# A change to a kernel

A Trainium2 kernel in Tile. Each change is traced through the code before it is run; then its result is given, and at the end why.

## The inputs

From the reference program:

~~~python
D_MODEL = 1024
BATCH = 1
SEQ = 256
DEPTH = 2
N_MIXERS = 4
HEAD_DIM = 64
N_HEADS_GROUP = D_MODEL // (N_MIXERS * HEAD_DIM)
GROUP_WIDTH = N_HEADS_GROUP * HEAD_DIM
MIX_WIDTH = N_MIXERS * GROUP_WIDTH
Q_BLK = 128
GRID_W = 64
NA_ROWS = 8
NA_COLS = 16
DIFF_QK_DIM = HEAD_DIM // 2
DIL_PATTERNS = ((128, 1), (512, 4), (2048, 16))
MLA_Q_RANK = D_MODEL // 4
MLA_KV_RANK = D_MODEL // 8
MLA_NOPE = HEAD_DIM
MLA_ROPE = HEAD_DIM // 2
MLA_V = HEAD_DIM
ROPE_THETA = 10000.0
T5_BUCKETS = 32
T5_MAX_DIST = 1024
T5_HEADS = 2 * N_HEADS_GROUP
D_FF = ((8 * D_MODEL + 3 * 256 - 1) // (3 * 256)) * 256
IN_WIDTH = 9 * GROUP_WIDTH + MLA_Q_RANK + MLA_KV_RANK + MLA_ROPE
EPS = 1e-6
SB_HEADS = D_MODEL // HEAD_DIM
SW_Q_HEADS = D_MODEL // HEAD_DIM
SW_KV_HEADS = max(1, SW_Q_HEADS // 8)
SW_GROUP = SW_Q_HEADS // SW_KV_HEADS
SW_IN = (SW_Q_HEADS + 2 * SW_KV_HEADS) * HEAD_DIM
WINDOW = 128
BLOCK = 128
ROPE_THETA_2 = 500000.0
ROT_DIM = HEAD_DIM // 4
N_MIXERS_2 = 2
def setup_inputs(seed=0):
    out = dict(first_inputs(seed))
    for name, value in second_inputs(seed + 1).items():
        if name != "x":
            out[name + "_2"] = value
    return out
def setup_inputs(seed=0):
    import zlib
    import numpy as np
    out = dict(_drawn_inputs(seed))
    spreads = {}
    factors = {'na_rpb': 3.742,
     'mla_q_norm': 8.0,
     'mla_kv_norm': 5.839,
     'norm_gains_2': 2.668,
     'sw_q_gain_2': 8.0,
     'sw_k_gain_2': 8.0,
     'sw_sinks_2': 125.171}
    for name, (base, spread) in spreads.items():
        noise = np.random.default_rng([zlib.crc32(name.encode()), seed]).standard_normal(out[name].shape)
        drawn = base * np.exp(spread * noise) if base else spread * noise
        out[name] = __import__('jax').numpy.asarray(drawn.astype(out[name].dtype))
    for name, factor in factors.items():
        out[name] = (out[name] * factor).astype(out[name].dtype)
    return out
~~~

## The kernel

This version passes the check below. Parts that the changes do not touch are left out, as marked.

~~~python
import math
from contextlib import ExitStack
import numpy as np
import concourse.bass as bass
import concourse.tile as tile
from concourse import mybir
from concourse._compat import with_exitstack
F32 = mybir.dt.float32
F32R = mybir.dt.float32r
BF16 = mybir.dt.bfloat16
I32 = mybir.dt.int32
AF = mybir.ActivationFunctionType
ALU = mybir.AluOpType
PSUM = bass.MemoryType.PSUM
D = 1024
S = 256
DEPTH = 2
NF = 22
DFF = NF * 128
EPS = 1e-6
NEG = -1e30
STAGES = 99
UNITS_PER_CHUNK = 2
def weight_units():
    units = []
    def add(key, name, idx, k0, nk, c0, nc):
        units.append((key, name, idx, k0, nk, c0, nc))
    def ffn(tag, gate, up, down):
        def dn(f):
            add((tag, "d", f), down[0], down[1], f, 1, 0, D)
# ... lines 31 to 42 left out
    def qkv(tag, name, idx, qc, kc, vc, parts="vqk"):
        for part in parts:
            if part == "v":
                for j in range(2):
                    add((tag, "v", j), name, idx, 4 * j, 4, vc, 256)
            else:
                c = qc if part == "q" else kc
                for j in range(2):
                    add((tag, part, j), name, idx, 0, 8, c + 128 * j, 128)
    for l in range(DEPTH):
        for j in range(4):
            add((("low", l), j), "w_in", (l,), 2 * j, 2, 2304, 416)
        for m, parts in ((1, "v"), (None, ""), (1, "qk"), (0, "vqk"), (2, "vqk")):
            if m is None:
                add((("uq", l), 0), "w_uq", (l,), 0, 2, 0, 384)
                add((("ukv", l), 0), "w_ukv", (l,), 0, 1, 0, 512)
            else:
                b = 768 * m
                qkv(("mix", l, m), "w_in", (l,), b, b + 256, b + 512, parts)
# ... lines 62 to 64 left out
    for i in range(DEPTH):
        n = "ffn_w_gate_up_2"
        ffn(("ffn2", i, 0), (n, (i, 0), 0), (n, (i, 0), DFF), ("ffn_w_down_2", (i, 0)))
        if i == 0:
            for g, parts in ((0, "v"), (1, "v"), (0, "qk"), (1, "qk"), (2, "vqk"), (3, "vqk")):
                qkv(("sb", g), "sb_w_in_2", (0,), 256 * g, D + 256 * g, 2 * D + 256 * g, parts)
            for k in range(8):
                add((("sbo",), k), "sb_w_out_2", (0,), k, 1, 0, D)
        else:
            for g in (4, 0, 1, 2, 3):
                for j in range(2):
# ... lines 76 to 80 left out
C_ID = 0
C_NA = C_ID + 128
C_SW = C_NA + 64
C_NU = C_SW + 384
C_RQ = C_NU + 128
C_RK = C_RQ + 64
C_IF = C_RK + 64
C_END = C_IF + 8
C_SB = C_END
C_LC = C_SB + 384
C_ALL = C_LC + 384
R_QG = 0
R_KG = 64
R_SI = 128
R_LA = 144
R_MQ = R_LA + 256
R_MK = R_MQ + 512
R_SU = R_MK + 256
R_END = R_SU + 128
# ... lines 100 to 127 left out
def t5_buckets():
    rel = np.arange(-255, 256)
    n = np.abs(rel)
    large = 8 + (np.log(np.maximum(n, 1) / 8) / math.log(128) * 8).astype(np.int64)
    return np.where(rel > 0, 16, 0) + np.where(n < 8, n, np.minimum(large, 15))
def two_pi_parts():
    parts, rest = [], 2 * math.pi
    for _ in range(4):
        m, e = math.frexp(rest)
        part = math.ldexp(math.floor(m * 256), e - 8)
        parts.append(part)
        rest -= part
    parts.append(float(np.float32(rest)))
    return parts
@with_exitstack
def kernel_body(ctx: ExitStack, tc: tile.TileContext, x_in, wst, gains, rows, pos, rpb, t5, cst_in, out):
    nc = tc.nc
    PE, ACT, DVE, POOL = nc.tensor, nc.scalar, nc.vector, nc.gpsimd
    pc = ctx.enter_context(tc.tile_pool(name="const", bufs=1))
    wk = ctx.enter_context(tc.tile_pool(name="work", bufs=2))
    pp = ctx.enter_context(tc.tile_pool(name="psum", bufs=4, space=PSUM))
    units = weight_units()
    chunks = []
    at = 0
    slot = []
# ... lines 153 to 161 left out
    raw = {}
    split = {}
    done = {"load": 0, "split": 0}
    held = [False]
    RAW_BUFS, W_BUFS, LIVE = 3, 7, 6
    def load_chunk(c):
        off, n = chunks[c]
        t = wk.tile([128, n], F32, name="raw", tag="raw", bufs=RAW_BUFS)
        nc.sync.dma_start(out=t, in_=wst[off:off + 128 * n].rearrange("(p n) -> p n", p=128))
        raw[c] = t
    def loads_to(c):
        while done["load"] <= min(c, len(chunks) - 1):
            load_chunk(done["load"])
            done["load"] += 1
    def split_piece(n, engine):
        ch, o, w = slot[n]
        loads_to(ch + RAW_BUFS - 1)
        hi = wk.tile([128, w], F32R, name="wh", tag="wh", bufs=W_BUFS)
        lo = wk.tile([128, w], F32R, name="wl", tag="wl", bufs=W_BUFS)
        src = raw[ch][:, o:o + w]
        ACT.activation(out=hi, in_=src, func=AF.Copy)
        engine.tensor_tensor(out=lo, in0=src, in1=hi.bitcast(F32), op=ALU.subtract)
        split[n] = (hi, lo)
        if n + 1 == len(slot) or slot[n + 1][0] != ch:
            del raw[ch]
    def ahead(n, engine=None):
        while done["split"] <= min(n, len(units) - 1):
            split_piece(done["split"], engine or DVE)
            done["split"] += 1
    def unit(key):
        n = index[key]
        ahead(n)
        return split[n]
    def pump(live=None, engine=None):
        while not held[0] and len(split) < (live or LIVE) and done["split"] < len(units):
            ahead(done["split"], engine)
    def free(key):
        del split[index[key]]
        pump()
    cst = pc.tile([128, C_END], F32, name="cst")
    row = pc.tile([128, R_END], F32, name="row")
    x = pc.tile([128, 2, D], F32, name="x")
    hh = pc.tile([128, 2, 8, 128], F32R, name="hh")
    hl = pc.tile([128, 2, 8, 128], F32R, name="hl")
    ident = cst[:, C_ID:C_ID + 128]
    zero = pc.tile([128, 1], F32, name="zero")
    mhalf = pc.tile([128, 8], F32, name="mhalf")
    maskb = pc.tile([128, 384], BF16, name="maskb")
    identb = pc.tile([128, 128], BF16, name="identb")
    bias_d = pc.tile([128, 4, 384], F32, name="bias_d")
    bias_c = pc.tile([128, 4, 384], F32, name="bias_c")
    lam = pc.tile([128, 2], F32, name="lam")
    rope = pc.tile([128, 2, 2, 8], F32, name="rope")
    def small(w, name):
        return wk.tile([128, w], F32, name=name, tag=name, bufs=3)
    def gbank(name):
        return pp.tile([128, 512], F32, name=name, tag="g", bufs=4)
    def dbank(name):
        return pp.tile([128, 512], F32, name=name, tag="d", bufs=4)
    def bc(ap, shape):
        return ap.to_broadcast(shape)
    def rsqrt_guess(v, w, div):
        h, y = small(8, "rh")[:, :w], small(8, "ry")[:, :w]
        POOL.tensor_tensor(out=y, in0=v, in1=mhalf[:, :w], op=ALU.pow)
        DVE.tensor_scalar(out=h, in0=v, scalar1=-0.5, scalar2=None, op0=ALU.mult)
        return y, h, div
    def rsqrt_step(y, h, div, w):
        t, z = small(8, "rt")[:, :w], small(8, "rz")[:, :w]
        f = div ** 0.5
        if w == 1:
            DVE.scalar_tensor_tensor(out=t, in0=y, scalar=h, in1=y, op0=ALU.mult, op1=ALU.mult)
        else:
            DVE.tensor_tensor(out=t, in0=y, in1=y, op=ALU.mult)
            DVE.tensor_tensor(out=t, in0=t, in1=h, op=ALU.mult)
        DVE.tensor_scalar(out=t, in0=t, scalar1=f, scalar2=1.5 * f, op0=ALU.mult, op1=ALU.add)
        DVE.tensor_tensor(out=z, in0=t, in1=y, op=ALU.mult)
        return z
    def rsqrt(v, w, div):
        return rsqrt_step(*rsqrt_guess(v, w, div), w)
    gain_t = {}
    gain_n = [0]
    def gains_to(n):
        while gain_n[0] <= min(n, 10):
            t = wk.tile([128, D], F32, name="gb", tag="gb", bufs=2)
            nc.sync.dma_start(out=t, in_=gains[gain_n[0]:gain_n[0] + 1, :].broadcast_to([128, D]))
            gain_t[gain_n[0]] = t
            gain_n[0] += 1
    def x_rstd(i):
        ss = small(2, "ss")
        for j in range(2):
            jk = wk.tile([128, 512], F32, name="junk", tag="t", bufs=3)
            ACT.activation(out=jk, in_=x[:, i, j * 512:(j + 1) * 512], func=AF.Square, accum_out=ss[:, j:j + 1])
        v = small(1, "sv")
        DVE.tensor_scalar(out=v, in0=ss[:, 0:1], scalar1=ss[:, 1:2], scalar2=EPS * D, op0=ALU.add, op1=ALU.add)
        return rsqrt(v, 1, D)
    xns = {}
    def norm_pre(n, i):
        r = x_rstd(i)
        for j in range(2):
            xn = wk.tile([128, 512], F32, name="xn", tag="p", bufs=3)
            sl = slice(j * 512, (j + 1) * 512)
            DVE.scalar_tensor_tensor(out=xn, in0=x[:, i, sl], scalar=r, in1=gain_t[n][:, sl], op0=ALU.mult, op1=ALU.mult)
            xns[i, j] = xn
        if i == 1:
            del gain_t[n]
            gains_to(n + 2)
    def norm_post(i):
        for j in range(2):
            xn = xns.pop((i, j))
            ps = gbank("tp")
            for k in range(4):
                PE.transpose(ps[:, k * 128:(k + 1) * 128], xn[:, k * 128:(k + 1) * 128], ident)
            hilo(ps, hh[:, i, 4 * j:4 * j + 4, :].rearrange("p k t -> p (k t)"),
                 hl[:, i, 4 * j:4 * j + 4, :].rearrange("p k t -> p (k t)"))
    def finish(i, banks, scale, nxt):
        for j in range(2):
            residual(i, j, banks[i][j], scale)
        if nxt == 4:
# ... lines 280 to 283 left out
            nxt = 5
        if nxt is not None:
            norm_pre(nxt, i)
        else:
            for j in range(2):
                sl = slice(j * 512, (j + 1) * 512)
                nc.sync.dma_start(out=out[0, i * 128:(i + 1) * 128, sl], in_=x[:, i, sl])
    def residual(i, j, ps, scale=None):
        sl = slice(j * 512, (j + 1) * 512)
        if scale is None:
            DVE.tensor_tensor(out=x[:, i, sl], in0=ps, in1=x[:, i, sl], op=ALU.add)
        else:
            DVE.scalar_tensor_tensor(out=x[:, i, sl], in0=ps, scalar=scale, in1=x[:, i, sl], op0=ALU.mult, op1=ALU.add)
    def mm3(ps, lh, ll, rh, rl, first, last):
        PE.matmul(ps, lhsT=lh, rhs=rh, start=first, stop=False)
        PE.matmul(ps, lhsT=ll, rhs=rh, start=False, stop=False)
        PE.matmul(ps, lhsT=lh, rhs=rl, start=False, stop=last)
    def gemm_a(key, ps):
        wh, wl = unit(key)
        for k in range(8):
            sl = slice(k * 128, (k + 1) * 128)
            mm3(ps, wh[:, sl], wl[:, sl], hh[:, :, k, :], hl[:, :, k, :], k == 0, k == 7)
            if k == 3:
                yield
        free(key)
        yield
    def gemm_b(keys, outs, n, nk, tiles=(0, 1)):
        for i in tiles:
            for u, key in enumerate(keys):
                wh, wl = unit(key)
                for kk in range(nk):
                    k = u * nk + kk
                    sl = slice(kk * n, (kk + 1) * n)
                    mm3(outs[i], hh[:, i, k, :], hl[:, i, k, :], wh[:, sl], wl[:, sl], k == 0, k == 7)
                if i == 1:
                    free(key)
                yield
    def rows_product(key, ah, al, banks, i, first=False, last=False, halves=(0, 1)):
        wh, wl = unit(key)
        tk = slice(i * 128, (i + 1) * 128)
        for j in halves:
            sl = slice(j * 512, (j + 1) * 512)
            mm3(banks[i][j], ah[:, tk], al[:, tk], wh[:, sl], wl[:, sl], first, last)
        if i == 1 and 1 in halves:
            free(key)
    SKEW = 5
    def rows_steps(keys, acts, scale, nxt):
        banks = [[dbank("o") for _ in range(2)] for _ in range(2)]
        n = len(keys)
        def ready(c):
            while acts(c) is None:
                yield "wait"
# ... lines 336 to 346 left out
        held[0] = True
# ... lines 348 to 351 left out
        held[0] = False
        pump(W_BUFS, POOL)
        held[0] = True
        for c in range(n - SKEW + 1, n - 2):
            rows_product(keys[c], *acts(c), banks, 1)
            if c == n - SKEW + 1:
                held[0] = False
                pump(W_BUFS, POOL)
                held[0] = True
        rows_product(keys[n - 2], *acts(n - 2), banks, 1, halves=(0,))
        rows_product(keys[n - 1], *acts(n - 1), banks, 1, last=True, halves=(0,))
        if nxt is not None:
            norm_post(0)
        rows_product(keys[n - 2], *acts(n - 2), banks, 1, halves=(1,))
        rows_product(keys[n - 1], *acts(n - 1), banks, 1, last=True, halves=(1,))
        finish(1, banks, scale, nxt)
        held[0] = False
        pump()
    def hilo(src, hi, lo):
        ACT.activation(out=hi, in_=src, func=AF.Copy)
        DVE.tensor_tensor(out=lo, in0=src, in1=hi.bitcast(F32), op=ALU.subtract)
    def act_tiles():
        return (wk.tile([128, 256], F32R, name="ah", tag="ah", bufs=8),
                wk.tile([128, 256], F32R, name="al", tag="al", bufs=8))
    def drain(gen):
        for _ in gen:
            pass
    def ffn(tag, scale, nxt):
        if tag == ("ffn", 0):
            load_hank(1)
        acts = {}
        heads = [gbank("gu") for _ in range(2)]
# ... lines 384 to 390 left out
        for i in range(2):
            sg = wk.tile([128, 256], F32, name="sg", tag="sg", bufs=2)
# ... lines 393 to 397 left out
        def steps(n):
            for _ in range(n):
                next(down, None)
        for f in range(2, NF):
            ps = gbank("gu")
            drain(gemm_a((tag, "g", f), ps[:, 0:256]))
            if f == 2:
                pt = gbank("aT")
                for i in range(2):
                    for g in range(2):
                        PE.transpose(pt[:, g * 256 + i * 128:g * 256 + (i + 1) * 128], sgs[i][:, g * 128:(g + 1) * 128], ident)
                for g in range(2):
                    acts[g] = act_tiles()
                    hilo(pt[:, g * 256:(g + 1) * 256], *acts[g])
            if f == 3:
                steps(2)
            if f == 12 and tag == ("ffn", 0):
                na_bias(1)
            drain(gemm_a((tag, "u", f), ps[:, 256:512]))
            sg = wk.tile([128, 256], F32, name="sg", tag="sg", bufs=2)
            ACT.activation(out=sg, in_=ps[:, 0:256], func=AF.Silu)
            DVE.tensor_tensor(out=sg, in0=ps[:, 256:512], in1=sg, op=ALU.mult)
            acts[f] = act_tiles()
            hilo(sg, *acts[f])
            if 3 <= f < NF - 1:
                steps(2)
                acts.pop(f - 4, None)
        drain(down)
    def pipeline(tasks, fill, rate, lag=1):
        n = len(tasks)
        fill.rate = rate
        for t in range(n + 2 * lag):
            if t < n:
                tasks[t][0]()
            fill()
            if 0 <= t - 2 * lag < n:
                tasks[t - 2 * lag][2]()
            fill()
            if 0 <= t - lag < n:
                tasks[t - lag][1]()
            fill()
    class Filler:
        def __init__(self, gen):
            self.gen = gen
            self.seen = set()
            self.credit = 0.0
            self.rate = 1.0
        def step(self):
            v = next(self.gen, "end")
            if v == "end":
                return None
            if v is not None:
                self.seen.add(v)
            return v != "wait"
        def __call__(self, n=None):
            self.credit = min(self.credit + (self.rate if n is None else n), 3.0)
            while self.credit >= 1.0:
                self.credit -= 1.0
                if not self.step():
                    break
        def until(self, mark):
            while mark not in self.seen:
                assert self.step() is not None, mark
    def softmax_rows(ps, widths, t, mn, p, sm, bias, start=None):
        for b, (sl, bb) in enumerate(zip(widths, bias)):
            DVE.tensor_tensor_reduce(out=t[:, sl], in0=ps[:, sl], in1=bb, scale=-1.0,
                                     scalar=1e30 if start is None else start,
                                     op0=ALU.add, op1=ALU.min, accum_out=mn[:, b:b + 1])
            ACT.activation(out=p[:, sl], in_=t[:, sl], func=AF.Exp, scale=-1.0, bias=mn[:, b:b + 1],
                           accum_out=sm[:, b:b + 1])
    HALVES = (slice(0, 256), slice(256, 512))
    def transposed_p(p, n):
        ps = gbank("pT")
        return ps
    na_t, hanks = {}, {}
    def load_hank(l):
        hanks[l] = []
        for h in range(4):
            t = wk.tile([128, 6, 64], F32, name="hank", tag="qk", bufs=6)
            for rl in range(2):
                nc.sync.dma_start(out=t[rl * 64:(rl + 1) * 64],
                                  in_=bass.AP(rpb.tensor, rpb.offset + ((l * 4 + h) * 15 + 5 - rl) * 127,
                                              [[1, 64], [127, 6], [1, 64]]))
            hanks[l].append(t)
    def na_bias(l):
        na_t[l] = []
        for h in range(4):
            t = wk.tile([128, 6, 64], F32, name="na", tag="na", bufs=4)
            DVE.tensor_tensor(out=t, in0=hanks[l][h][:, :, ::-1],
                              in1=cst[:, C_NA:C_NA + 64].unsqueeze(1).to_broadcast([128, 6, 64]), op=ALU.add)
            na_t[l].append(t)
    def first_attention(l, nxt):
        marks = {}
        vt, qt, kt = {}, {}, {}
        mix = {k: None for k in range(8)}
        def qkv_fill(m, scale):
            ps = dbank("v")
            yield from gemm_b([(("mix", l, m), "v", j) for j in range(2)], [ps[:, 0:256], ps[:, 256:512]], 256, 4)
            t = wk.tile([128, 2, 256], F32, name="v", tag="v", bufs=3)
            ACT.activation(out=t.rearrange("p a b -> p (a b)"), in_=ps, func=AF.Copy)
            vt[m] = t
            for part, store in (("q", qt), ("k", kt)):
                ps = dbank(part)
                for j in range(2):
                    yield from gemm_a((("mix", l, m), part, j), ps[:, j * 256:(j + 1) * 256])
                t = wk.tile([128, 2, 256], F32, name="qk", tag="qk", bufs=6)
                ACT.activation(out=t.rearrange("p a b -> p (a b)"), in_=ps, func=AF.Copy,
                               scale=scale if part == "q" else 1.0)
                store[m] = t
            yield ("qkv", m)
        def out_fill():
            while mix[2] is None:
                yield "wait"
            order = (6, 7, 2, 3, 0, 1, 4, 5)
            yield from rows_steps([(("wo", l), k) for k in order], lambda c: mix[order[c]], None, nxt)
            yield "out"
        def all_fill():
            yield from qkv_fill(1, 32.0 ** -0.5)
            yield from qkv_fill(0, 0.125)
            yield from qkv_fill(2, 0.125)
            yield from out_fill()
        fill = Filler(all_fill())
        lows = [(("low", l), j) for j in range(4)]
        cqh = wk.tile([128, 2, 3, 128], F32R, name="cqh", tag="cqh", bufs=1)
        cql = wk.tile([128, 2, 3, 128], F32R, name="cql", tag="cql", bufs=1)
        kcat, qcat, v3 = [], [], wk.tile([128, 2, 256], F32, name="v", tag="v", bufs=3)
        def low(i):
            ps = dbank("low")
            for u, key in enumerate(lows):
                wh, wl = unit(key)
                for kk in range(2):
                    k = 2 * u + kk
                    sl = slice(kk * 416, (kk + 1) * 416)
                    mm3(ps[:, 0:416], hh[:, i, k, :], hl[:, i, k, :], wh[:, sl], wl[:, sl], k == 0, k == 7)
                if i == 1:
                    free(key)
            ss = small(2, "ss")
            jk = wk.tile([128, 512], F32, name="junk", tag="t", bufs=3)
            ACT.activation(out=jk[:, 0:256], in_=ps[:, 0:256], func=AF.Square, accum_out=ss[:, 0:1])
            ACT.activation(out=jk[:, 256:384], in_=ps[:, 256:384], func=AF.Square, accum_out=ss[:, 1:2])
            v = small(2, "sw")
            DVE.tensor_scalar(out=v[:, 0:1], in0=ss[:, 0:1], scalar1=EPS * 256, scalar2=None, op0=ALU.add)
            DVE.tensor_scalar(out=v[:, 1:2], in0=ss[:, 1:2], scalar1=2.0, scalar2=EPS * 256, op0=ALU.mult, op1=ALU.add)
            r = rsqrt(v, 2, 256)
            c = wk.tile([128, 384], F32, name="cqn", tag="p", bufs=3)
            DVE.scalar_tensor_tensor(out=c[:, 0:256], in0=ps[:, 0:256], scalar=r[:, 0:1],
                                     in1=row[:, R_MQ + 256 * l:R_MQ + 256 * (l + 1)], op0=ALU.mult, op1=ALU.mult)
            DVE.scalar_tensor_tensor(out=c[:, 256:384], in0=ps[:, 256:384], scalar=r[:, 1:2],
                                     in1=row[:, R_MK + 128 * l:R_MK + 128 * (l + 1)], op0=ALU.mult, op1=ALU.mult)
            kc = wk.tile([128, 4, 96], F32, name="kcat", tag="cat", bufs=4)
            t = wk.tile([128, 2, 2, 16], F32, name="rt", tag="rt2", bufs=1)
# ... lines 549 to 552 left out
            def four(ap):
                return ap.unsqueeze(1).to_broadcast([128, 4, 16])
            POOL.tensor_tensor(out=kc[:, :, 64:80], in0=four(t[:, 0, 0, :]), in1=four(t[:, 1, 1, :]), op=ALU.subtract)
            POOL.tensor_tensor(out=kc[:, :, 80:96], in0=four(t[:, 0, 1, :]), in1=four(t[:, 1, 0, :]), op=ALU.add)
            kcat.append(kc)
            return c
        def low_t(i, c):
            ps = gbank("tp")
            for k in range(3):
                PE.transpose(ps[:, k * 128:(k + 1) * 128], c[:, k * 128:(k + 1) * 128], ident)
            hilo(ps[:, 0:384], cqh[:, i].rearrange("p k t -> p (k t)"), cql[:, i].rearrange("p k t -> p (k t)"))
        def up(i):
# ... lines 565 to 576 left out
            qc = wk.tile([128, 4, 96], F32, name="qcat", tag="cat", bufs=4)
            ACT.activation(out=qc[:, :, 0:64], in_=q3[:, :, 0:64], func=AF.Copy, scale=96.0 ** -0.5)
            t = wk.tile([128, 2, 4, 2, 16], F32, name="rtq", tag="rtq", bufs=1)
            for j in range(2):
                cs = cst[:, C_RQ + 32 * i + 16 * j:C_RQ + 32 * i + 16 * j + 16]
                cs = cs.unsqueeze(1).unsqueeze(1).to_broadcast([128, 4, 2, 16])
                DVE.tensor_tensor(out=t[:, j], in0=q3[:, :, 64:96].rearrange("p h (a b) -> p h a b", a=2), in1=cs, op=ALU.mult)
            POOL.tensor_tensor(out=qc[:, :, 64:80], in0=t[:, 0, :, 0, :], in1=t[:, 1, :, 1, :], op=ALU.subtract)
            POOL.tensor_tensor(out=qc[:, :, 80:96], in0=t[:, 0, :, 1, :], in1=t[:, 1, :, 0, :], op=ALU.add)
            k3 = p2.rearrange("p (h d) -> p h d", h=4)
            ACT.activation(out=kcat[i][:, :, 0:64], in_=k3[:, :, 0:64], func=AF.Copy)
            DVE.tensor_copy(out=v3[:, i].rearrange("p (h d) -> p h d", h=4), in_=k3[:, :, 64:128])
            qcat.append(qc)
        def cat_t(cat, store, hp):
            ps = gbank("tp")
            for h in range(2):
                for i in range(2):
                    o = (2 * h + i) * 128
                    PE.transpose(ps[0:96, o:o + 128], cat[i][:, 2 * hp + h, :], ident)
            t = wk.tile([128, 2, 256], F32, name="qk", tag="qk", bufs=6)
            ACT.activation(out=t[0:96].rearrange("p a b -> p (a b)"), in_=ps[0:96, :], func=AF.Copy)
            store[3, hp] = t
        c0 = low(0)
        fill(2)
        norm_post(1)
        pump()
        c1 = low(1)
        low_t(0, c0)
        fill(2)
        up(0)
        low_t(1, c1)
        fill(2)
        up(1)
        if l == 0:
            prepare_more()
        fill(3)
        for hp in range(2):
            cat_t(qcat, qt, hp)
            cat_t(kcat, kt, hp)
            fill(1)
        vt[3] = v3
        state = {}
        def scores(m, h, c=None):
            ps = gbank("s")
            for i in range(2):
                if m == 3:
                    q, k, pr = qt[3, h // 2][:, h % 2], kt[3, h // 2][:, h % 2], slice(0, 96)
                elif c is None:
                    q, k, pr = qt[m][:, h // 2], kt[m][:, h // 2], slice((h % 2) * 64, (h % 2) * 64 + 64)
                else:
                    o = (h % 2) * 64 + 32 * c
                    q, k, pr = qt[m][:, h // 2], kt[m][:, h // 2], slice(o, o + 32)
                PE.matmul(ps[:, i * 256:(i + 1) * 256], lhsT=q[pr, i * 128:(i + 1) * 128], rhs=k[pr, :], start=True, stop=True)
            p = wk.tile([128, 512], F32, name="p", tag="p", bufs=3)
            mn, sm, rc = small(2, "mn"), small(2, "sm"), small(2, "rc")
            if m == 3:
                DVE.tensor_reduce(out=mn, in_=ps.rearrange("p (a b) -> p a b", a=2), axis=mybir.AxisListType.X, op=ALU.max)
                DVE.tensor_scalar(out=mn, in0=mn, scalar1=-1.0, scalar2=None, op0=ALU.mult)
                for i in range(2):
                    ACT.activation(out=p[:, HALVES[i]], in_=ps[:, HALVES[i]], func=AF.Exp, bias=mn[:, i:i + 1],
                                   accum_out=sm[:, i:i + 1])
            else:
                t = wk.tile([128, 512], F32, name="t", tag="t", bufs=3)
                if m == 0:
                    ps4 = ps.rearrange("p (i a b) -> p i a b", i=2, a=4)
                    bias = [na_t[l][h][:, 2 - 2 * i:6 - 2 * i].rearrange("p a b -> p (a b)") for i in range(2)]
                else:
                    bt = bias_d if m == 1 else bias_c
                    bias = [bt[:, h, 128 - 128 * i:384 - 128 * i] for i in range(2)]
                softmax_rows(ps, HALVES, t, mn, p, sm, bias)
            DVE.reciprocal(out=rc, in_=sm)
            return p, rc
        def transposes(p, name):
            ps = gbank(name)
            for kk in range(2):
                for i in range(2):
                    o = (kk * 2 + i) * 128
                    PE.transpose(ps[:, o:o + 128], p[:, i * 256 + kk * 128:i * 256 + kk * 128 + 128], ident)
            pt = wk.tile([128, 512], F32, name="pt", tag="pt", bufs=2)
            ACT.activation(out=pt, in_=ps, func=AF.Copy)
            return pt
        def plain_head(m, h):
            base = {3: 6, 0: 0, 2: 4}[m]
            def s1():
                if m != 3:
                    fill.until(("qkv", m))
                p, rc = scores(m, h)
                for i in range(2):
                    DVE.tensor_scalar(out=p[:, HALVES[i]], in0=p[:, HALVES[i]], scalar1=rc[:, i:i + 1], scalar2=None, op0=ALU.mult)
                state[m, h] = p
            def s2():
                state[m, h] = transposes(state[m, h], "pT")
            def s3():
                pt = state.pop((m, h))
                if h % 2 == 0:
                    state[m, "o"] = gbank("o")
                ps = state[m, "o"]
                o = (h % 2) * 64
                for kk in range(2):
                    PE.matmul(ps[o:o + 64, 0:256], lhsT=vt[m][:, kk, h * 64:(h + 1) * 64], rhs=pt[:, kk * 256:(kk + 1) * 256],
                              start=kk == 0, stop=kk == 1)
                if h % 2 == 1:
                    a = act_tiles()
                    hilo(ps[:, 0:256], *a)
                    mix[base + h // 2] = a
            return s1, s2, s3
        def diff_head(h):
            def s1():
                fill.until(("qkv", 1))
                p0, r0 = scores(1, h, 0)
                for i in range(2):
                    DVE.tensor_scalar(out=p0[:, HALVES[i]], in0=p0[:, HALVES[i]], scalar1=r0[:, i:i + 1], scalar2=None, op0=ALU.mult)
                fill()
                p1, r1 = scores(1, h, 1)
                DVE.tensor_scalar(out=r1, in0=r1, scalar1=lam[:, l:l + 1], scalar2=-1.0, op0=ALU.mult, op1=ALU.mult)
                for i in range(2):
                    DVE.scalar_tensor_tensor(out=p0[:, HALVES[i]], in0=p1[:, HALVES[i]], scalar=r1[:, i:i + 1],
                                             in1=p0[:, HALVES[i]], op0=ALU.mult, op1=ALU.add)
                state[1, h] = p0
            def s2():
                state[1, h] = transposes(state[1, h], "pT")
            def s3():
                pt = state.pop((1, h))
                if h == 0:
                    state[1, "o"] = dbank("o1")
                ps = state[1, "o"]
                for i in range(2):
                    for kk in range(2):
                        PE.matmul(ps[:, i * 256 + h * 64:i * 256 + (h + 1) * 64],
                                  lhsT=pt[:, (kk * 2 + i) * 128:(kk * 2 + i + 1) * 128],
                                  rhs=vt[1][:, kk, h * 64:(h + 1) * 64], start=kk == 0, stop=kk == 1)
                if h == 3:
                    sq = wk.tile([128, 512], F32, name="sq", tag="t", bufs=3)
                    ACT.activation(out=sq, in_=ps, func=AF.Square)
                    ss = small(8, "ss8")
                    DVE.tensor_reduce(out=ss, in_=sq.rearrange("p (a d) -> p a d", d=64), axis=mybir.AxisListType.X, op=ALU.add)
                    DVE.tensor_scalar(out=ss, in0=ss, scalar1=EPS * 64, scalar2=None, op0=ALU.add)
                    r = rsqrt(ss, 8, 64)
                    on = wk.tile([128, 512], F32, name="on", tag="p", bufs=3)
                    on3 = on.rearrange("p (a d) -> p a d", d=64)
                    DVE.tensor_tensor(out=on3, in0=ps.rearrange("p (a d) -> p a d", d=64),
                                      in1=r.unsqueeze(2).to_broadcast([128, 8, 64]), op=ALU.mult)
                    POOL.tensor_tensor(out=on3, in0=on3, in1=row[:, R_SU + 64 * l:R_SU + 64 * (l + 1)].unsqueeze(1).to_broadcast([128, 8, 64]),
                                       op=ALU.mult)
                    state[1, "on"] = on
            return s1, s2, s3
        def diff_out():
            on = state.pop((1, "on"))
            ps = gbank("oT")
            for j in range(2):
                for i in range(2):
                    PE.transpose(ps[:, (j * 2 + i) * 128:(j * 2 + i + 1) * 128], on[:, i * 256 + j * 128:i * 256 + j * 128 + 128], ident)
            for j in range(2):
                a = act_tiles()
                hilo(ps[:, j * 256:(j + 1) * 256], *a)
                mix[2 + j] = a
        def nothing():
            pass
# ... lines 735 to 738 left out
        def s3b():
            s3()
            diff_out()
# ... lines 742 to 745 left out
    def stick(nxt):
# ... lines 747 to 749 left out
        def values(groups):
            ps = {g: dbank("v") for g in groups}
            for i in range(2):
                for g in groups:
                    yield from gemm_b([(("sb", g), "v", j) for j in range(2)], {i: ps[g][:, 256 * i:256 * i + 256]}, 256, 4, (i,))
                yield f"tile{i}"
            for g in groups:
                t = wk.tile([128, 2, 256], F32, name="v", tag="v", bufs=3)
                ACT.activation(out=t.rearrange("p a b -> p (a b)"), in_=ps[g], func=AF.Copy)
                vt[g] = t
        def group(g):
            if g not in vt:
                yield from values((g,))
            for part, store in (("q", qt), ("k", kt)):
                ps = dbank(part)
                for j in range(2):
                    yield from gemm_a((("sb", g), part, j), ps[:, j * 256:(j + 1) * 256])
                t = wk.tile([128, 2, 256], F32, name="qk", tag="qk", bufs=6)
                ACT.activation(out=t.rearrange("p a b -> p (a b)"), in_=ps, func=AF.Copy,
                               scale=0.125 if part == "q" else 1.0)
                store[g] = t
            yield ("qkv", g)
        def out_fill():
            yield from rows_steps([(("sbo",), k) for k in range(8)], lambda c: mix[c], None, nxt)
            yield "out"
        def all_fill():
            yield from values((0, 1))
            for g in range(4):
                yield from group(g)
            yield from out_fill()
# ... lines 780 to 784 left out
        def head(n):
# ... lines 786 to 788 left out
            def s1():
                fill.until(("qkv", g))
                q, k = qt[g][:, h // 2], kt[g][:, h // 2]
                ps = gbank("z")
                PE.matmul(ps[:, 0:384], lhsT=identb, rhs=maskb, start=True, stop=False)
                PE.matmul(ps[:, 0:256], lhsT=k[pr, 0:128], rhs=q[pr, :], start=False, stop=False)
                PE.matmul(ps[:, 256:384], lhsT=k[pr, 128:256], rhs=q[pr, 128:256], start=False, stop=True)
                a = wk.tile([128, 384], F32, name="az", tag="t", bufs=3)
                ACT.activation(out=a, in_=ps[:, 0:384], func=AF.Abs)
                ACT.activation(out=a, in_=a, func=AF.Exp, scale=-1.0)
                ACT.activation(out=a, in_=a, func=AF.Ln, bias=1.0)
                sp = wk.tile([128, 384], F32, name="sp", tag="p", bufs=3)
                DVE.scalar_tensor_tensor(out=sp, in0=ps[:, 0:384], scalar=0.0, in1=a, op0=ALU.max, op1=ALU.add)
                state[n] = (ps, sp)
            def s2():
                ps, sp = state[n]
                nu, no = cst[:, C_NU:C_NU + 128], cst[:, C_NU:C_NU + 1].to_broadcast([128, 128])
                PE.matmul(ps[:, 0:256], lhsT=nu, rhs=sp[:, 0:256], start=False, stop=False, skip_group_check=True)
                PE.matmul(ps[:, 128:256], lhsT=no, rhs=sp[:, 256:384], start=False, stop=False, skip_group_check=True)
                PE.matmul(ps[:, 256:384], lhsT=nu, rhs=sp[:, 256:384], start=False, stop=True, skip_group_check=True)
                w = wk.tile([128, 384], F32, name="w", tag="pt", bufs=2)
                ACT.activation(out=w, in_=ps[:, 0:384], func=AF.Exp)
                state[n] = w
            def s3():
                w = state.pop(n)
                if h % 2 == 0:
                    state["o"] = gbank("o")
                ps = state["o"]
                PE.matmul(ps[pr, 0:256], lhsT=vt[g][:, 0, h * 64:(h + 1) * 64], rhs=w[:, 0:256], start=True, stop=False)
                PE.matmul(ps[pr, 128:256], lhsT=vt[g][:, 1, h * 64:(h + 1) * 64], rhs=w[:, 256:384], start=False, stop=True)
                if h % 2 == 1:
                    a = act_tiles()
                    hilo(ps[:, 0:256], *a)
                    mix[n // 2] = a
# ... lines 823 to 825 left out
    def window(nxt):
# ... lines 827 to 830 left out
        def squares(ps, heads):
            n = 2 * heads
            sq = wk.tile([128, 2, heads, 64], F32, name="sq", tag="t", bufs=3)
            ACT.activation(out=sq, in_=ps, func=AF.Square)
            ss = small(8, "ss8")[:, 0:n]
            DVE.tensor_reduce(out=ss, in_=sq.rearrange("p i h d -> p (i h) d"), axis=mybir.AxisListType.X, op=ALU.add)
            DVE.tensor_scalar(out=ss, in0=ss, scalar1=EPS * 64, scalar2=None, op0=ALU.add)
            return rsqrt_guess(ss, n, 64)
        def normed(ps, heads, gcol, guess):
            n = 2 * heads
            r = rsqrt_step(*guess, n)
            y = wk.tile([128, 2, heads, 64], F32, name="qn", tag="p", bufs=3)
            for i in range(2):
                DVE.tensor_tensor(out=y[:, i], in0=ps[:, i], in1=r[:, i * heads:(i + 1) * heads].unsqueeze(2).to_broadcast([128, heads, 64]), op=ALU.mult)
            y3 = y.rearrange("p i h d -> p (i h) d")
            POOL.tensor_tensor(out=y3, in0=y3, in1=row[:, gcol:gcol + 64].unsqueeze(1).to_broadcast([128, n, 64]), op=ALU.mult)
            for i in range(2):
                y16 = y[:, i, :, 0:16].rearrange("p h (a b) -> p h a b", a=2)
                t = wk.tile([128, 2, heads, 2, 8], F32, name="rts", tag="rtq", bufs=1)
                for j in range(2):
                    POOL.tensor_tensor(out=t[:, j], in0=y16, in1=rope[:, i, j].unsqueeze(1).unsqueeze(1).to_broadcast([128, heads, 2, 8]), op=ALU.mult)
                POOL.tensor_tensor(out=y[:, i, :, 0:8], in0=t[:, 0, :, 0, :], in1=t[:, 1, :, 1, :], op=ALU.subtract)
                POOL.tensor_tensor(out=y[:, i, :, 8:16], in0=t[:, 0, :, 1, :], in1=t[:, 1, :, 0, :], op=ALU.add)
            return y
        def transposed(y):
            ps = gbank("tp")
            for j in range(2):
                for i in range(2):
                    PE.transpose(ps[:, (j * 2 + i) * 128:(j * 2 + i + 1) * 128],
                                 y[:, i, 2 * j:2 * j + 2, :].rearrange("p h d -> p (h d)"), ident)
            t = wk.tile([128, 2, 256], F32, name="qk", tag="qk", bufs=6)
            ACT.activation(out=t.rearrange("p a b -> p (a b)"), in_=ps, func=AF.Copy)
            return t
        def kv_done(ps, guess):
            ps3 = ps.rearrange("p (i c) -> p i c", i=2)
            y = normed(ps3[:, :, 0:128].rearrange("p i (h d) -> p i h d", h=2), 2, R_KG, guess)
            k4 = wk.tile([128, 2, 4, 64], F32, name="k4", tag="p", bufs=3)
            POOL.tensor_copy(out=k4.rearrange("p i (h c) d -> p (i h) c d", c=2),
                             in_=y.rearrange("p i h d -> p (i h) d").unsqueeze(2).to_broadcast([128, 4, 2, 64]))
            kT.append(k4)
        def in_fill():
            pend = None
            for g in (4, 0, 1, 2, 3):
                ps = dbank("qkv")
                keys = [(("sw", g), j) for j in range(2)]
                for n, _ in enumerate(gemm_b(keys, [ps[:, 0:256], ps[:, 256:512]], 256, 4)):
                    if n == 1 and pend is not None:
                        pend()
                        pend = None
                        yield ("q", g - 1)
                    elif n == 1 and g == 4:
                        yield "tile0"
                    else:
                        yield
                ps3 = ps.rearrange("p (i c) -> p i c", i=2)
                if g == 4:
                    v = wk.tile([128, 2, 128], F32, name="v", tag="v", bufs=3)
# ... lines 888 to 890 left out
                    pend = lambda ps=ps, guess=guess: kv_done(ps, guess)
                else:
                    ps4 = ps.rearrange("p (i h d) -> p i h d", i=2, h=4)
                    guess = squares(ps4, 4)
                    def pend(g=g, ps4=ps4, guess=guess):
                        qn[g] = normed(ps4, 4, R_QG, guess)
# ... lines 897 to 900 left out
        def all_fill():
            yield from in_fill()
            yield
            yield from rows_steps([(("swo",), k) for k in range(8)], lambda c: mix[c], None, nxt)
            yield "out"
        def q_ready(g):
            if g < 4 and g not in qT:
                fill.until(("q", g))
                qT[g] = transposed(qn.pop(g))
        fill = Filler(all_fill())
        fill.until("tile0")
        norm_post(1)
        pump()
        fill.until(("q", 1))
        kT[0] = transposed(kT[0])
        q_ready(0)
        state = {}
        WID = (slice(0, 256), slice(256, 384))
        def head(n):
            g, h = divmod(n, 4)
            o = (h % 2) * 64
            pr = slice(o, o + 64)
            kv = n // 8
            def s1():
                q_ready(g)
                q, k = qT[g][:, h // 2], kT[0][:, kv]
                ps = gbank("s")
                PE.matmul(ps[:, 0:256], lhsT=q[pr, 128:256], rhs=k[pr, :], start=True, stop=True)
                PE.matmul(ps[:, 256:384], lhsT=q[pr, 0:128], rhs=k[pr, 0:128], start=True, stop=True)
                t = wk.tile([128, 384], F32, name="t", tag="t", bufs=3)
                p = wk.tile([128, 384], F32, name="p", tag="p", bufs=3)
                mn, sm, rc, es = small(2, "mn"), small(2, "sm"), small(2, "rc"), small(2, "es")
                softmax_rows(ps, WID, t, mn, p, sm, [cst[:, C_SW:C_SW + 256], cst[:, C_SW + 256:C_SW + 384]],
                             start=nsink[:, n:n + 1])
                ACT.activation(out=es, in_=mn, func=AF.Exp, bias=row[:, R_SI + n:R_SI + n + 1])
                DVE.tensor_tensor(out=sm, in0=sm, in1=es, op=ALU.add)
                DVE.reciprocal(out=rc, in_=sm)
                for b in range(2):
                    DVE.tensor_scalar(out=p[:, WID[b]], in0=p[:, WID[b]], scalar1=rc[:, b:b + 1], scalar2=None, op0=ALU.mult)
                state[n] = p
                if h == 3:
                    q_ready(g + 1)
            def s2():
                p = state[n]
                ps = gbank("pT")
                for c, src in enumerate((256, 0, 128)):
                    PE.transpose(ps[:, c * 128:(c + 1) * 128], p[:, src:src + 128], ident)
                pt = wk.tile([128, 384], F32, name="pt", tag="pt", bufs=2)
                ACT.activation(out=pt, in_=ps[:, 0:384], func=AF.Copy)
                state[n] = pt
            def s3():
                pt = state.pop(n)
                if h % 2 == 0:
                    state["o"] = gbank("o")
                ps = state["o"]
                v = vv[0]
                PE.matmul(ps[pr, 0:256], lhsT=v[:, 0, kv * 64:kv * 64 + 64], rhs=pt[:, 0:256], start=True, stop=False)
                PE.matmul(ps[pr, 128:256], lhsT=v[:, 1, kv * 64:kv * 64 + 64], rhs=pt[:, 256:384], start=False, stop=True)
                if h % 2 == 1:
                    a = act_tiles()
                    hilo(ps[:, 0:256], *a)
                    mix[n // 2] = a
            return s1, s2, s3
        pipeline([head(n) for n in range(16)], fill, 0.4, 2)
        fill.until("out")
    nsink = pc.tile([128, 16], F32, name="nsink")
    def load_t5():
        tiles = []
        for h in range(8):
            t = wk.tile([128, 384], F32, name="hank", tag="qk", bufs=6)
            nc.sync.dma_start(out=t, in_=bass.AP(t5.tensor, t5.offset + h * 511, [[1, 128], [1, 384]]))
            tiles.append(t)
        return tiles
    def prepare():
        DVE.memset(mhalf, -0.5)
        DVE.memset(zero, 0.0)
        nc.sync.dma_start(out=x[:, 0], in_=x_in[0, 0:128, :])
        gains_to(0)
        nc.sync.dma_start(out=cst, in_=cst_in[:, 0:C_END])
        loads_to(0)
        nc.sync.dma_start(out=x[:, 1], in_=x_in[0, 128:256, :])
        loads_to(2)
        norm_pre(0, 0)
        ahead(1)
        norm_post(0)
        norm_pre(0, 1)
        ahead(5)
        nc.sync.dma_start(out=row, in_=rows.broadcast_to([128, R_END]))
        load_hank(0)
    def prepare_more():
        na_bias(0)
        tiles = load_t5()
        pi = pc.tile([128, 2], I32, name="pi")
        nc.sync.dma_start(out=pi, in_=pos)
        extra = []
        for c in (C_LC, C_SB):
            t = wk.tile([128, 384], F32, name="extra", tag="t", bufs=3)
            nc.sync.dma_start(out=t, in_=cst_in[:, c:c + 384])
            extra.append(t)
        for h in range(4):
            DVE.tensor_tensor(out=bias_d[:, h], in0=tiles[h][:, ::-1], in1=zero.to_broadcast([128, 384]), op=ALU.add)
        for h in range(4):
            DVE.tensor_tensor(out=bias_c[:, h], in0=tiles[4 + h][:, ::-1], in1=extra[0], op=ALU.add)
        DVE.tensor_copy(out=maskb, in_=extra[1])
        DVE.tensor_copy(out=identb, in_=ident)
        DVE.tensor_scalar(out=nsink, in0=row[:, R_SI:R_SI + 16], scalar1=-1.0, scalar2=None, op0=ALU.mult)
        DVE.tensor_scalar(out=row[:, R_QG:R_QG + 64], in0=row[:, R_QG:R_QG + 64], scalar1=0.125, scalar2=None, op0=ALU.mult)
        for l in range(DEPTH):
            li = 0.8 - 0.6 * math.exp(-0.3 * l)
            v = row[:, R_LA + 128 * l:R_LA + 128 * (l + 1)].rearrange("p (a b d) -> p a b d", a=2, b=2)
            pr = pc.tile([128, 2, 32], F32, name=f"lp{l}")
            DVE.tensor_tensor(out=pr, in0=v[:, :, 0, :], in1=v[:, :, 1, :], op=ALU.mult)
            s2 = pc.tile([128, 2], F32, name=f"ls{l}")
            DVE.tensor_reduce(out=s2, in_=pr, axis=mybir.AxisListType.X, op=ALU.add)
            ACT.activation(out=s2, in_=s2, func=AF.Exp)
            DVE.tensor_tensor(out=lam[:, l:l + 1], in0=s2[:, 0:1], in1=s2[:, 1:2], op=ALU.subtract)
            DVE.tensor_scalar(out=lam[:, l:l + 1], in0=lam[:, l:l + 1], scalar1=li, scalar2=None, op0=ALU.add)
            sl = slice(R_SU + 64 * l, R_SU + 64 * (l + 1))
            DVE.tensor_scalar(out=row[:, sl], in0=row[:, sl], scalar1=1.0 - li, scalar2=None, op0=ALU.mult)
        pf = pc.tile([128, 2], F32, name="pf")
        DVE.tensor_copy(out=pf, in_=pi)
        ang = pc.tile([128, 2, 8], F32, name="ang")
        m = pc.tile([128, 2, 8], F32, name="angm")
        for i in range(2):
            DVE.tensor_scalar(out=ang[:, i], in0=cst[:, C_IF:C_IF + 8], scalar1=pf[:, i:i + 1], scalar2=None, op0=ALU.mult)
        magic = 1.5 * 2.0 ** 23
        for j, shift in ((0, 0.25), (1, 0.0)):
            DVE.tensor_scalar(out=m, in0=ang, scalar1=1.0 / (2 * math.pi), scalar2=shift, op0=ALU.mult, op1=ALU.add)
            DVE.tensor_scalar(out=m, in0=m, scalar1=magic, scalar2=None, op0=ALU.add)
            DVE.tensor_scalar(out=m, in0=m, scalar1=-magic, scalar2=-shift, op0=ALU.add, op1=ALU.add)
            a = pc.tile([128, 2, 8], F32, name=f"red{j}")
            for n, part in enumerate(two_pi_parts()):
                DVE.scalar_tensor_tensor(out=a, in0=m, scalar=-part, in1=ang if n == 0 else a, op0=ALU.mult, op1=ALU.add)
            pi32 = float(np.nextafter(np.float32(math.pi), np.float32(0)))
            DVE.tensor_scalar(out=a, in0=a, scalar1=pi32, scalar2=-pi32, op0=ALU.min, op1=ALU.max)
            ACT.activation(out=rope[:, :, j], in_=a, func=AF.Sin)
    with tc.manual_schedule():
        prepare()
        stages = []
        for l in range(DEPTH):
            stages.append((first_attention, (l,), 2 * l + 1))
            stages.append((ffn, (("ffn", l), None), 2 * l + 2))
        stages.append((ffn, (("ffn2", 0, 0), 0.5), 6))
        stages.append((stick, (), 7))
        stages.append((ffn, (("ffn2", 0, 1), 0.5), 8))
        stages.append((ffn, (("ffn2", 1, 0), 0.5), 9))
        stages.append((window, (), 10))
        stages.append((ffn, (("ffn2", 1, 1), 0.5), None))
        for n, (f, args, nxt) in enumerate(stages[:STAGES]):
            f(*args, nxt if n + 1 < min(STAGES, len(stages)) else None)
def layout(inputs):
    a = {k: np.asarray(v) for k, v in inputs.items()}
    parts = []
    us = weight_units()
    for c0 in range(0, len(us), UNITS_PER_CHUNK):
        cols = []
        for _, name, idx, k0, nk, c, n in us[c0:c0 + UNITS_PER_CHUNK]:
            w = a[name][idx][k0 * 128:(k0 + nk) * 128, c:c + n]
            cols.append(w.reshape(nk, 128, n).transpose(1, 0, 2).reshape(128, nk * n))
        parts.append(np.concatenate(cols, axis=1).reshape(-1))
    gains = np.concatenate([
        a["attn_norm"][0:1], a["ffn_norm"][0:1], a["attn_norm"][1:2], a["ffn_norm"][1:2],
        a["final_norm"].reshape(1, D), a["norm_gains_2"].reshape(6, D)])
    rows = np.concatenate([a[k].reshape(-1) for k in (
        "sw_q_gain_2", "sw_k_gain_2", "sw_sinks_2", "diff_lambda", "mla_q_norm", "mla_kv_norm", "diff_subln")])
    return {
        "x": a["x"],
        "w": np.concatenate(parts),
        "gains": gains,
        "rows": rows.reshape(1, R_END),
        "pos": np.ascontiguousarray(a["positions_2"].reshape(2, 128).T),
# ... lines 1072 to 1075 left out
_OUTS = [((1, S, D), "float32")]
def kernel(**inputs):
# ... lines 1078 to 1083 left out
    for name, v in layout(inputs).items():
        arrays[f"in_{name}_dram"] = v
        args.append(nc.dram_tensor(f"in_{name}_dram", v.shape, _mybir.dt.from_np(v.dtype), kind="ExternalInput").ap())
    for i, (shape, dtype) in enumerate(_OUTS):
        dt = _mybir.dt.from_np(np.dtype(dtype))
        args.append(nc.dram_tensor(f"out_{i}_dram", shape, dt, kind="ExternalOutput").ap())
# ... lines 1090 to 1094 left out
~~~

## The check

Each version is built for the chip and then run in the instruction-level simulator with its race detector on. The run must end, and the outputs must be finite and agree with the reference within bounds. A version can fail by a data race, a semaphore race, a deadlock, NaN or inf, wrong values, a read of memory that it has not written, or a refusal by the build. The simulator fills memory that was never written with NaN and refuses most reads of bytes that still belong to an earlier tile. Tile gives a tile its slot at its first write; tiles of one tag take their slots in the order in which the code first writes them, while other ready work may be reordered; a deadlock over slots is found when the kernel is built.

## Change 1, to the kernel above

~~~diff
--- before.py
+++ after.py
@@ -475,7 +475,7 @@
         for h in range(4):
             t = wk.tile([128, 6, 64], F32, name="hank", tag="qk", bufs=6)
             for rl in range(2):
-                nc.sync.dma_start(out=t[rl * 64:(rl + 1) * 64],
+                POOL.dma_start(out=t[rl * 64:(rl + 1) * 64],
                                   in_=bass.AP(rpb.tensor, rpb.offset + ((l * 4 + h) * 15 + 5 - rl) * 127,
                                               [[1, 64], [127, 6], [1, 64]]))
             hanks[l].append(t)
@@ -660,6 +660,8 @@
             def s1():
                 if m != 3:
                     fill.until(("qkv", m))
+                if m == 0 and l not in na_t:
+                    na_bias(l)
                 p, rc = scores(m, h)
                 for i in range(2):
                     DVE.tensor_scalar(out=p[:, HALVES[i]], in0=p[:, HALVES[i]], scalar1=rc[:, i:i + 1], scalar2=None, op0=ALU.mult)
@@ -967,10 +969,13 @@
     def load_t5():
         tiles = []
         for h in range(8):
-            t = wk.tile([128, 384], F32, name="hank", tag="qk", bufs=6)
+            tag, bufs = ("qk", 6) if h < 6 else ("pt", 2)
+            t = wk.tile([128, 384], F32, name="hank", tag=tag, bufs=bufs)
             nc.sync.dma_start(out=t, in_=bass.AP(t5.tensor, t5.offset + h * 511, [[1, 128], [1, 384]]))
             tiles.append(t)
         return tiles
+    tiles, extra = [], []
+    pi = pc.tile([128, 2], I32, name="pi")
     def prepare():
         DVE.memset(mhalf, -0.5)
         DVE.memset(zero, 0.0)
@@ -986,22 +991,19 @@
         norm_pre(0, 1)
         ahead(5)
         nc.sync.dma_start(out=row, in_=rows.broadcast_to([128, R_END]))
-        load_hank(0)
-    def prepare_more():
-        na_bias(0)
-        tiles = load_t5()
-        pi = pc.tile([128, 2], I32, name="pi")
+        tiles.extend(load_t5())
         nc.sync.dma_start(out=pi, in_=pos)
-        extra = []
         for c in (C_LC, C_SB):
-            t = wk.tile([128, 384], F32, name="extra", tag="t", bufs=3)
+            t = wk.tile([128, 384], F32, name="extra", tag="v", bufs=3)
             nc.sync.dma_start(out=t, in_=cst_in[:, c:c + 384])
             extra.append(t)
+    def prepare_more():
         for h in range(4):
             DVE.tensor_tensor(out=bias_d[:, h], in0=tiles[h][:, ::-1], in1=zero.to_broadcast([128, 384]), op=ALU.add)
         for h in range(4):
             DVE.tensor_tensor(out=bias_c[:, h], in0=tiles[4 + h][:, ::-1], in1=extra[0], op=ALU.add)
         DVE.tensor_copy(out=maskb, in_=extra[1])
+        load_hank(0)
         DVE.tensor_copy(out=identb, in_=ident)
         DVE.tensor_scalar(out=nsink, in0=row[:, R_SI:R_SI + 16], scalar1=-1.0, scalar2=None, op0=ALU.mult)
         DVE.tensor_scalar(out=row[:, R_QG:R_QG + 64], in0=row[:, R_QG:R_QG + 64], scalar1=0.125, scalar2=None, op0=ALU.mult)
~~~

### Trace

**Step 1. The hunks, in order.**
- `load_hank`: the DMA moves from `nc.sync` to `POOL.dma_start`; tag `qk` (6 slots), shape [128, 6, 64].
- `plain_head.s1`: `na_bias(l)` now runs at the first head of mixer 0 when `l not in na_t`; it reads the four hanks and writes tag `na` (4 slots).
- `load_t5`: tiles 0 to 5 stay in `qk`; tiles 6 and 7 go to tag `pt` (2 slots).
- `tiles`, `extra` and `pi` become names of the enclosing kernel function; `pi` stays a [128, 2] I32 constant.
- `prepare`: `load_hank(0)` leaves; `load_t5`, the `pi` load and the two `extra` loads arrive. `extra` moves from tag `t` to tag `v` (3 slots).
- `prepare_more`: `na_bias(0)` leaves, and `load_hank(0)` is inserted after the `maskb` copy.

**Step 2. The POOL DMA.** Is a DMA from this engine legal with this operand? The transfer is fp32 to fp32 with no transpose, the destination is SBUF partitions 0-63 or 64-127, and the innermost run has 64 elements. The Trainium skill's DMA page lists transpose as the feature that needs SP or ACT; neither a cast nor a transpose is present. Tile attaches the semaphores. This closes on legality.

**Step 3. Names and first writers.** `tiles.extend(load_t5())` runs in `prepare`, where `load_t5` is already defined. `extra.append(t)` fills both entries before `prepare_more` reads `extra[0]` and `extra[1]`. `pi` is written by its DMA before `DVE.tensor_copy(out=pf, in_=pi)`. `row` is loaded in `prepare` as before. For l = 1, `ffn` under `("ffn", 0)` calls `load_hank(1)` and, at f == 12, `na_bias(1)`, so `1 in na_t` and the new call is skipped. No unwritten read appears.

**Step 4. Tag `pt`.** T5 tiles 6 and 7 hold both slots until the `bias_c` reads. The other writers of `pt` in this stage come from `transposes`, called in the head tasks after `prepare_more`. The readers precede the next writers, so this tag closes.

**Step 5. Tag `v` through the first attention.** The question is who needs a `v` slot before `prepare_more` releases the two `extra` tiles. A slot is given at the first write, so `v3 = wk.tile(... tag="v", bufs=3)` takes none at creation.

First writes in code order:
1. `extra[0]`, in `prepare`: slot 0.
2. `extra[1]`: slot 1.
3. The next one comes from the walk of `first_attention(0)`.

The walk, with `Filler` at rate 1.0 and credit 0:
- `low(0)`, then `fill(2)`: steps 1 and 2 of `qkv_fill(1)`, the i = 0 trips of `gemm_b` for keys v0 and v1.
- `norm_post(1)`, `low(1)`, `low_t(0, c0)`, then `fill(2)`: steps 3 and 4, the i = 1 trips, each ending in `free(key)`.
- `up(0)`: `DVE.tensor_copy(out=v3[:, i]...)` is the first write of `v3`: slot 2. All three are held.
- `low_t(1, c1)`, then `fill(2)`: step 5 resumes after `gemm_b` and issues `t = wk.tile([128, 2, 256], F32, name="v", tag="v", bufs=3)` and its `ACT.activation`. This is a fourth `v` tile. It needs slot 0, still held by `extra[0]`.

`extra[0]` is released only after the four `bias_c` additions on DVE, in `prepare_more`, which is called after `up(1)`. So the ACT copy of mixer 1's values waits for DVE instructions that the code writes later.

**Step 6. Does DVE reach those additions while ACT waits?** A release written later is not in itself a cycle: in the passing code T5 tiles 6 and 7 waited on the sync queue for `bias_d` reads that followed them, and DVE could reach those. Here the waiting engine is ACT, so the DVE instructions in between must not depend on the blocked ACT copy or on ACT work behind it.

Step 5 goes on to `gemm_a` for q0 and yields at k == 3. Step 6 of the filler ends q0 with `free(key)`, which calls `pump()`.

The live splits are counted by hand. `ahead(5)` splits units 0-5: four lows, v0, v1. `low(1)` frees the four lows, and the pump splits 6-9: uq, ukv, q0, q1. Filler steps 3 and 4 free v0 and v1, and 10-11 (k0, k1) follow. Six are live. Freeing q0 leaves five, below `LIVE` = 6, and `held[0]` is False. Hence unit 12 is split:
- `ACT.activation(out=hi, in_=src, func=AF.Copy)`, behind the blocked value copy on ACT;
- `engine.tensor_tensor(out=lo, in0=src, in1=hi.bitcast(F32), ...)` with `engine` = DVE, which needs `hi`.

The Trainium skill's PSUM page states that the ScalarE and VectorE queues are strict FIFO. The cycle is therefore: ACT value copy waits for the release of `extra[0]`; the release waits for `bias_c` on DVE; `bias_c` stands behind the `lo` subtraction; that needs `hi`; `hi` stands behind the value copy on ACT. The hidden lines of `up` are not needed for this cycle.

Could the builder lift `bias_c` ahead of the subtraction? Its operands are DMA-loaded and ready early, so a reordering scheduler could. The stages, however, are traced inside `with tc.manual_schedule():`, which points to code order on each engine. This is the remaining doubt.

**Step 7. Tag `qk`.** The same question for the hanks. T5 tiles 0-5 hold all six slots until the bias additions, and no attention tile in `qk` is written before `prepare_more`: the q copy of mixer 1 falls on filler step 9. After the bias reads, `load_hank(0)` takes four slots, held until `na_bias(0)`, now in `s1` of mixer 0's first head.

After `prepare_more`, `fill(3)` runs steps 7-9; step 9 writes the q tile of mixer 1 (fifth slot). `cat_t(qcat, qt, 0)` takes the sixth. `cat_t(kcat, kt, 0)` on ACT is the seventh tile and needs a hank's slot.

That release waits for `na_bias(0)` on DVE. Before mixer 0's first head calls `na_bias`, the filler has run up to the mark `("qkv", 0)`, in earlier fills or at the latest in `fill.until(("qkv", 0))`, and this frees several units. Each free gives a split with `hi` on ACT, behind the blocked `kt[3, 0]` copy, and `lo` on DVE ahead of `na_bias(0)`. In code order this is a second cycle of the same form, whatever the unprinted task order is.

In the earlier code `na_bias(0)` stood at the head of `prepare_more`, so the hanks' slots were free before `cat_t` ran.

**Step 8. Remaining places.** Tag `na` has four slots; `na_bias(0)` takes four, and `na_bias(1)` comes an entire `ffn` later, after the last read by mixer 0. The new `wk` tiles are no larger than the other tiles of their tags (384 columns against 512 in `qk` and `pt`, and 512 in `v`), so slot sizes do not grow. No PSUM bank is touched by the diff. Nothing further arises.

**Step 9. Weighing.** The first fault met is the fourth `v` tile, three slots being held by two early constants and `v3`. The hanks in `qk` follow as a second cycle. Both are cycles between the in-order ACT and DVE queues through tile slots, and a slot deadlock is found when the kernel is built. No value or race fault was found that would come earlier. The forecast is a deadlock, with the doubt limited to how freely the builder reorders DVE work under the manual schedule.

Verdict before the run: it deadlocks (chance of passing: 7 in 100).

### Result

The version deadlocked.

~~~text
DeadlockException: Deadlock detected!
Tile v_432 (needed by I-433, InstActivation from kernel.py::497) is waiting for a slot of tag 'v' (without tag= or offset=, a tile's tag is its name) of pool 'work' (bufs=3); all of that tag's slots are held by extra_198, extra_200, v_204.
Tile raw_480 (needed by I-481, InstDMACopy from kernel.py::170) is waiting for a slot of tag 'raw' (without tag= or offset=, a tile's tag is its name) of pool 'work' (bufs=3); all of that tag's slots are held by raw_324, raw_384, raw_459.
Tile k_593 (needed by I-594, InstMatmult from kernel.py::298) is waiting for a slot of tag 'd' of pool 'psum' (bufs=4); all of that tag's slots are held by q_434, ukv_472, uq_465, v_256.
If the tiles on a line above must be live at the same time, raise bufs= for their tag or give some of them another tag.
  line 1092, in kernel: with _tile.TileContext(nc) as tc:
~~~

## Trying a fix

Step 5 found this: `v_432` is mixer 1's value copy, behind `extra_198`, `extra_200` and `v3` (`v_204`). The extras need a tag off `v`. Step 7's hanks fill `qk` too long, so here `na_bias` is moved ahead of `cat_t`; `t` rotates short-lived tiles there.

~~~diff
--- before.py
+++ after.py
@@ -611,4 +611,6 @@
             prepare_more()
         fill(3)
+        if l not in na_t:
+            na_bias(l)
         for hp in range(2):
             cat_t(qcat, qt, hp)
@@ -661,6 +663,4 @@
                 if m != 3:
                     fill.until(("qkv", m))
-                if m == 0 and l not in na_t:
-                    na_bias(l)
                 p, rc = scores(m, h)
                 for i in range(2):
@@ -995,5 +995,5 @@
         nc.sync.dma_start(out=pi, in_=pos)
         for c in (C_LC, C_SB):
-            t = wk.tile([128, 384], F32, name="extra", tag="v", bufs=3)
+            t = wk.tile([128, 384], F32, name="extra", tag="t", bufs=3)
             nc.sync.dma_start(out=t, in_=cst_in[:, c:c + 384])
             extra.append(t)
~~~

Up to `prepare_more`, tag `t` holds two extras and one `junk` tile, whose slot passes between ACT squares. Tag `v` holds `v3` and mixer 1's values. In `qk`, four hanks and one q tile make five; `na_bias` frees four before `cat_t`. The early loads and the POOL DMAs stay. The left-out lines of `up` could need two more `t` tiles at once, and the descriptors of the POOL DMAs are untried; both seem unlikely. Chance of passing: 88 in 100.

The patched version passed the check.

The run confirms that the build finds no slot cycle and the check passes with both moves (the `extra` tag and the place of `na_bias`, three hunks in all); the patched version was not run on a chip. It cures the fault: early T5 and `extra` loads and POOL DMAs stay. It gives up deferring `na_bias(0)` to mixer 0's first head. Neither move ran alone, so the need for the `na_bias` move is unproven. The remark on `up` guessed at left-out lines.

## Why change 1 failed

A tile's slot is given at its first write and returned after its last use; with code order kept on each engine, as under `tc.manual_schedule()`, a wait for a slot is a deadlock when the last use of every tile that holds one of the tag's slots stands, through strict-FIFO queues and data, behind the waiting instruction. The slot rule is the check's; the strict FIFO of ScalarE and VectorE comes from a skill page.

Before the change `extra` used tag `t` and was first written in `prepare_more`, so `v` held no constants, and `na_bias(0)` at the head of `prepare_more` released the hanks before `cat_t`.

On a chip. The build stops while the instructions are being ordered, so no program exists and nothing reaches a chip.

The trace in hindsight. Step 5 decided it, and step 6 supplied the cycle. Its count holds: four lows, two v units, uq, ukv, q0, q1, k0, k1 give units 0 to 11, so unit 12 is next. Step 8 is false in "comes an entire `ffn` later": `na_bias(1)` runs inside `ffn` 0, at f == 12. Its closing holds, since mixer 0 has finished. The doubt about reordering under `manual_schedule` in step 6 was left open; the build's deadlock settles it here. Step 7's second cycle, hanks holding `qk` until `na_bias(0)`, follows from printed lines but was not run alone. The patched version lacks it: `na_bias(0)` stands ahead of the `cat_t` calls.

To carry over. When a constant's load is moved earlier or put in another pool tag, count that tag's first writes in code order up to the constant's last read. If one finds every slot held, check whether the instruction that releases a slot must first wait, through any chain of queue order and data (here a weight split), on the blocked instruction. Count the same way when a constant's last read is moved later.
